# A change to a kernel

A Trainium2 kernel in raw Bass. Each change is traced through the code before it is run; then its result is given, and at the end why.

## The inputs

From the reference program:

~~~python
D_MODEL = 1024
BATCH = 1
SEQ = 256
DEPTH = 2
CHUNK = 64
N_MIXERS = 2
N_GLA_LAYERS = (DEPTH + 1) // 2
N_LRU_LAYERS = DEPTH // 2
EPS = 1e-6
GLA_HEADS = 4
GLA_DK = D_MODEL // 2 // GLA_HEADS
GLA_DV = D_MODEL // GLA_HEADS
GLA_QK = GLA_HEADS * GLA_DK
GLA_VD = GLA_HEADS * GLA_DV
GLA_GATE_RANK = 16
GLA_GATE_TAU = 16.0
GLA_IN = 2 * GLA_QK + 2 * GLA_VD + GLA_GATE_RANK
LRU_WIDTH = D_MODEL
LRU_BLOCKS = 4
LRU_BLOCK_W = LRU_WIDTH // LRU_BLOCKS
CONV_W = 4
LRU_C = 8.0
N_EXPERTS = 16
N_GROUPS = 4
EXPERTS_PER_GROUP = N_EXPERTS // N_GROUPS
TOP_K = 2
D_EXPERT = 512
DEPTH_2 = 1
GRID_W = 64
CTX_LEN = 256
CONV_W_2 = 3
M_HEADS = 4
M_HEAD_DIM = 128
M_WIDTH = M_HEADS * M_HEAD_DIM
M_CHUNK = 64
A_HEADS = 4
A_SUB_DIM = 64
A_V_DIM = 2 * A_SUB_DIM
A_WIDTH = A_HEADS * A_V_DIM
Q_BLOCK = 128
ROPE_BASE = 10000.0
ROPE_FREQS = A_SUB_DIM // 4
S_HEADS = 8
S_HEAD_DIM = 64
S_WIDTH = S_HEADS * S_HEAD_DIM
S_GROUPS = 2
S_STATE = 128
S_CHUNK = 64
D_FF = 2816
N_BRANCH = 3
N_MOD = 6
def setup_inputs(seed=0):
    out = dict(first_inputs(seed))
    for name, value in second_inputs(seed + 1).items():
        if name != "x":
            out[name + "_2"] = value
    return out
def setup_inputs(seed=0):
    import zlib
    import numpy as np
    out = dict(_drawn_inputs(seed))
    spreads = {}
    factors = {'lru_b_r': 8.0,
     'lru_b_i': 8.0,
     'norm1_g_2': 3.977,
     'norm2_g_2': 3.55,
     'm_conv_b_2': 64.0,
     'm_igate_b_2': 48.711,
     'm_norm_g_2': 8.0,
     'a_qnorm_g_2': 8.0,
     'a_knorm_g_2': 8.0,
     'a_lambda_2': 8.0,
     'a_subln_g_2': 8.0,
     's_conv_b_2': 8.0,
     's_d_2': 64.0,
     's_norm_g_2': 6.748}
    for name, (base, spread) in spreads.items():
        noise = np.random.default_rng([zlib.crc32(name.encode()), seed]).standard_normal(out[name].shape)
        drawn = base * np.exp(spread * noise) if base else spread * noise
        out[name] = __import__('jax').numpy.asarray(drawn.astype(out[name].dtype))
    for name, factor in factors.items():
        out[name] = (out[name] * factor).astype(out[name].dtype)
    return out
~~~

## The kernel

This version passes the check below. Parts that the changes do not touch are left out, as marked.

~~~python
import math
from contextlib import ExitStack
import numpy as np
import concourse.bass as bass
from concourse import mybir
F32 = mybir.dt.float32
F32R = mybir.dt.float32r
ALU = mybir.AluOpType
ACT = mybir.ActivationFunctionType
AX = mybir.AxisListType.X
P = 128
D = 1024
KT = D // P
T = 256
TT = T // P
TC = 512
# ... lines 17 to 21 left out
M_H, A_H, S_H, SUB = 4, 4, 8, 64
# ... lines 23 to 30 left out
PLACES = 8 * P
PAIRED = 4 * P
BASES = [-3072, -2048, -1024] + [P * r for r in range(4)] + [PAIRED + 64 * r for r in range(8)] + [FEW_AT]
UNITS = (("pair", 0), ("full", 0), ("pair", 1), ("full", 1), ("pair", 2), ("full", 2), ("pair", 3),
         ("tile", 0), ("tile", 1), ("tile", 2), ("tile", 3), ("few", 0))
def ranks_of(n):
    what, i = UNITS[n]
# ... lines 38 to 40 left out
def place_tile(n):
    what, i = UNITS[n]
# ... lines 43 to 58 left out
    for n, (what, _) in enumerate(UNITS):
# ... lines 60 to 83 left out
USED_AT = {key: n for n, key in enumerate(USED)}
MOE_SPLIT = [key for key in USED if split_unit(key[0])]
NTH = {key: n for n, key in enumerate(MOE_SPLIT)}
AT = {key: n for n, key in enumerate(MOE_ORDER)}
MOD_CHUNKS = 12
RING = 6
# ... lines 90 to 99 left out
SLOT = 2048
C_ID, C_ONE, C_SGN, C_EPS, C_IOTA, C_TRI, C_RANGE, C_BACK, C_BASE, C_SLOT, C_BLK, C_ROT, C_COS, C_SIN, C_FWD, C_BWD, C_SEL, C_TALLY, C_END = np.cumsum(
    [0, 128, 128, 1, 1, 4, 16, 16, 16, 16, 9, 128, 128, 256, 256, 128, 128, 192, 16]).tolist()
def constants():
# ... lines 104 to 106 left out
    half = np.arange(P) // SUB
# ... lines 108 to 132 left out
    for q in range(4):
        for d in range(2):
# ... lines 135 to 137 left out
            for hd in range(S_H):
# ... lines 139 to 155 left out
        self.at = {}
    def __call__(self, sem, by=1):
        self.at[sem.name] = self.at.get(sem.name, 0) + by
# ... lines 159 to 161 left out
class Banks:
    def __init__(self, banks, ready, taken, turns):
        self.banks, self.ready, self.taken, self.n = banks, ready, taken, 0
# ... lines 165 to 168 left out
    def free(self, pe, b):
        filled = [n for n, at in enumerate(self.turns) if at == b]
# ... lines 171 to 178 left out
    def fill(self, pe, ahead=0):
        n = self.n + ahead
        if n == len(self.turns):
            b = self.following()
            self.free(pe, b)
            self.turns.append(b)
        return self.banks[self.turns[n]]
    def read(self, eng):
        eng.wait_ge(self.ready, self.n + 1)
# ... lines 188 to 190 left out
def build(nc, A, out):
# ... lines 192 to 199 left out
    def plan():
# ... lines 201 to 242 left out
        for j, chunk in enumerate(WITH_HEADS):
# ... lines 244 to 250 left out
        for half in range(2):
# ... lines 252 to 258 left out
            if j:
                yield "ff_down", tall(w_down, 256 * (j - 1))
        yield "ff_down", tall(w_down, 256 * (FF_PAIRS - 1))
    SLOTS = list(plan())
    OUT = [g for g, (what, _) in enumerate(SLOTS) if what in ("gla_out", "lru_out")]
    IN_SPLIT = [g for g, (what, _) in enumerate(SLOTS) if what == "gla_in"] + [g for i, g in enumerate(OUT) if i % 4]
    IN_NTH = {g: n for n, g in enumerate(IN_SPLIT)}
    IN_BY_TOKEN = IN_SPLIT[4:8]
    in_high_used = {}
# ... lines 268 to 273 stand in the diff
        def sb(name, shape):
            return ctx.enter_context(nc.sbuf_tensor(name, shape, F32))
        sems = {}
        def sem(name):
            if name not in sems:
                sems[name] = ctx.enter_context(nc.semaphore(name))
            return sems[name]
        with nc.sbuf_tensor("ring_low", [P, RING, SLOT], F32R) as ring_low:
            pass
        ring = sb("ring", [P, RING, SLOT])
# ... lines 284 to 286 left out
        with nc.sbuf_tensor("hh_low", [P, KT, TC], F32R) as hh_low:
            pass
        hh = sb("hh", [P, KT, TC])
# ... lines 290 to 295 left out
        with nc.sbuf_tensor("inv_rounded", [P, 4, TC], F32R) as inv_rounded:
# ... lines 297 to 311 left out
        pick = ctx.enter_context(nc.sbuf_tensor("pick", [P, TT, PLACES], F32R))
        put = ctx.enter_context(nc.sbuf_tensor("put", [P, 2, T], F32R))
        ident_rounded = ctx.enter_context(nc.sbuf_tensor("ident_rounded", [P, P], F32R))
        row_r_parts, row_m_parts = put[:, :, :], pick[:, 0, 0:2 * T].rearrange("p (o t) -> p o t", o=2)
        slot_rows = sb("slot_rows", [P, 2, T])
        ROOM = 28440
# ... lines 318 to 321 left out
        with nc.sbuf_tensor("parts", [P, max(MOE_PARTS, FF_PARTS)], F32R) as parts:
# ... lines 323 to 332 left out
        with nc.sbuf_tensor("work_rounded", [P, ROOM], F32R) as work_rounded:
# ... lines 334 to 336 left out
        def room(*shape, of=None):
            n = int(np.prod(shape))
            a = (work if of is None else of)[:, used[0]:used[0] + n]
            used[0] += n
            assert used[0] <= ROOM, (used, shape)
# ... lines 342 to 346 left out
        def again(at=0):
# ... lines 348 to 368 left out
        def act_banks():
            return Banks(banks[:4], sem("act_tile_ready"), sem("act_tile_taken"), act_turns)
# ... lines 371 to 383 left out
        gla_high, gla_h = room(4, D, of=work_rounded), room(KT, T, of=work_rounded)
        low_rank_parts = room(2, KT, 16, of=work_rounded)
        assert used[0] <= rows_from
# ... lines 387 to 400 left out
        r_own_parts = room(TT, 2, EXPERTS, of=work_rounded)
        assert used[0] <= r_from + KT * 4 * P
        again(moe_end)
        he_of = lambda b: hh[:, 4 + 2 * b:6 + 2 * b, T:TC]
        def th_at(n, b):
            return hh[:, 0, T:T + P] if UNITS[n][0] == "few" else hh[:, 2 * b:2 * b + 2, T:TC]
        def he_at(n, b):
            return hh[:, 4, T:T + P] if UNITS[n][0] == "few" else he_of(b)
        def y_part(n, o, m):
            return hh_low[:, 2 + o, T:TC] if UNITS[n][0] == "few" else inv_rounded[:, 2 * o + m, :]
# ... lines 411 to 413 left out
        assert used[0] <= ROOM - 1024
# ... lines 415 to 422 left out
        base2 = used[0]
# ... lines 424 to 430 left out
        hb_low = room(6, TC, of=work_rounded)
        again(x_at)
        hb_low_end = room(8, TC, of=work_rounded)
        again(qm_at)
        low_high, hb_high = room(2, D, of=work_rounded), room(KT, TC, of=work_rounded)
        inv_high = inv_rounded.rearrange("p (b a) t -> p b (a t)", b=2)
        assert used[0] <= upper
        assert upper + 9 * TC <= ROOM - 1024
        z_i, z_f, z_sp, z_e, z_inc, z_ir, z_fs, z_ms, z_one = [room(TC) for _ in range(9)]
# ... lines 440 to 445 left out
        assert used[0] <= ROOM - 1024
        again(base2)
        a_t, a_u, a_p0, a_p1, a_pt, a_o = room(TC), room(TC), room(TC), room(TC), room(2, 4, T), room(4, T)
        a_st = cond_t[:, 0:16].rearrange("p (b n) -> p b n", b=2)
        s_pad, _, s_x, s_xt = room(8, 2, 258), room(4, T), room(8, TC), room(4, 512)
        s_z = y_s
        s_zt = room(4, T)
        assert used[0] <= upper
# ... lines 454 to 457 left out
        again(base2)
        s_y, s_qm, s_e0, s_e1 = room(4, T), room(2, 4, T), room(4, T), room(4, T)
        s_e = ((s_e0, s_e1), tuple(s_xt[:, 2 * d:2 * d + 2, :].rearrange("p a (b t) -> p (a b) t", b=2) for d in range(2)))
        s_masked = (s_qm, hh[:, :, 0:T].rearrange("p (d a) t -> p d a t", d=2))
# ... lines 462 to 467 left out
        g_th = room(24, T)
        again(upper)
        merged_low = [room(4, T, of=work_rounded)]
        again(upper + 8 * T)
        merged_low.append(room(4, T, of=work_rounded))
        again(FF_PARTS)
        merged_high = room(8, T, of=work_rounded)
# ... lines 475 to 481 left out
        gla_y_low = room(KT, T, of=work_rounded)
        again(16424)
        lru_y_low = room(KT, T, of=work_rounded)
# ... lines 485 to 488 left out
        landed = [sem(f"slot_landed{i}") for i in range(RING)]
# ... lines 490 to 493 left out
        marks = {}
# ... lines 495 to 526 left out
        for hd in range(S_H):
# ... lines 528 to 531 left out
        def ring_half(n, b, of=ring):
            g = SPLIT[n]
            w = of[:, g % RING, :].rearrange("p (k n) -> p k n", k=KT)
            return w[:, 4 * b:4 * b + 4, :] if g in BY_TOKEN else w[:, :, b * P:(b + 1) * P]
        def high_half(n, b):
            return (inv_high if n % 2 else low_high)[:, b].rearrange("p (k n) -> p k n",
                                                                      k=4 if SPLIT[n] in BY_TOKEN else KT)
        def halves_of(n, b):
            return high_half(n, b), ring_half(n, b, of=ring_low)
        def hb_part(o, k):
            if not o:
                return hb_high[:, k, :].rearrange("p (s t) -> p s t", s=2)
# ... lines 544 to 549 stand in the diff
            return w[:, 4 * b:4 * b + 4, :] if g in IN_BY_TOKEN else w[:, :, b * P:(b + 1) * P]
        def in_high_half(n, b):
            tile = gla_high[:, 2 * (n % 2) + b, :]
            return tile.rearrange("p (k n) -> p k n", k=4 if IN_SPLIT[n] in IN_BY_TOKEN else KT)
        def out_part(o, which):
            return (gla_y_low, lru_y_low)[which] if o else gla_h
        def in_halves_of(n, b):
            return in_high_half(n, b), in_ring_half(n, b, of=ring_low)
        block = ctx.enter_context(nc.Block())
        @block.tensor
        def _(pe):
            c = Count()
            to_act, to_dve = act_banks(), dve_banks()
            slot = [0]
            def weights(what, kt):
                g = slot[0]
                assert SLOTS[g][0] == what, (g, SLOTS[g][0], what)
                pe.wait_ge(landed[g % RING], 16 * (g // RING + 1))
                slot[0] += 1
                return ring[:, g % RING, :].rearrange("p (k n) -> p k n", k=kt)
            def free_slot(sem_, value, back=1):
                freed[slot[0] - back] = (sem_, value)
            def close(banks_, ins):
                ins.then_inc(banks_.ready, 1)
                banks_.step()
            def linear(what, to, rhs, n, kt=KT, tiles=2, first=False, after={}):
                w = weights(what, kt)
# ... lines 577 to 585 left out
                free_slot(to.ready, to.n)
            def by_token(what, to, src, tiles):
                w = weights(what, KT)
# ... lines 589 to 593 left out
                free_slot(to.ready, to.n)
            def split_linear(to, streams):
                n = SPLIT_NTH[slot[0]]
                slot[0] += 1
                for m in range(2):
# ... lines 599 to 602 left out
                    for k in range(KT):
                        if n == 0 and m == 0:
                            pe.wait_ge(sem("hb_low"), k + 1)
                        for i, (a_, b_) in enumerate(PASSES):
# ... lines 607 to 609 left out
                    high_used[n, m] = (to.ready, to.n)
                free_slot(to.ready, to.n)
            def split_by_token(to):
                n = SPLIT_NTH[slot[0]]
                slot[0] += 1
                for t in range(4):
                    ps = to.fill(pe)
                    for k in range(KT):
# ... lines 618 to 620 left out
                        for i, (a_, b_) in enumerate(PASSES):
# ... lines 622 to 624 left out
                high_used[n, 0] = high_used[n, 1] = (to.ready, to.n)
                free_slot(to.ready, to.n)
            def in_linear(to, h_of):
                n = IN_NTH[slot[0]]
                slot[0] += 1
                for m in range(2):
# ... lines 631 to 633 left out
                    for k in range(KT):
                        for i, (a_, b_) in enumerate(PASSES):
# ... lines 636 to 638 left out
                    in_high_used[n, m] = (to.ready, to.n)
                free_slot(to.ready, to.n)
            def in_by_token(to, h_of):
                n = IN_NTH[slot[0]]
                slot[0] += 1
                for t in range(TT):
                    ps = to.fill(pe)
                    for k in range(KT):
# ... lines 647 to 649 left out
                        for i, (a_, b_) in enumerate(PASSES):
# ... lines 651 to 653 left out
                in_high_used[n, 0] = in_high_used[n, 1] = (to.ready, to.n)
                free_slot(to.ready, to.n)
            def norm_sum(parts, n, lhs=lambda k: ones, each=None, squared=False):
# ... lines 657 to 659 left out
                for k, part in enumerate(parts):
# ... lines 661 to 686 left out
            def mod_chunk(which, i, between=None):
# ... lines 688 to 698 left out
                free_slot(to_act.ready, to_act.n, back=2)
                free_slot(to_act.ready, to_act.n)
# ... lines 701 to 722 left out
            h = lambda k: hh[:, k, T:TC]
            token = lambda k, t: hh[:, k, t * P:(t + 1) * P]
            hb = lambda k: hh[:, k, :]
            def residual_out(what, rhs, which, j):
                w = weights(what, KT)
# ... lines 728 to 733 left out
                free_slot(to_dve.ready, to_dve.n)
            def residual_split(which, j):
                n = IN_NTH[slot[0]]
# ... lines 737 to 834 left out
            def experts(layer):
# ... lines 836 to 839 left out
                def router_chunks(count):
                    if summed[0] == 0:
                        pe.wait_ge(sem("cond_apart"), 1)
                    for n in range(summed[0], summed[0] + count):
                        for half in range(2):
# ... lines 845 to 850 left out
                            free_slot(sem("mod_used"), c(sem("mod_used")))
# ... lines 852 to 929 left out
                def whole_at(key, kt):
                    g = MOE_AT[layer] + AT[key]
                    pe.wait_ge(landed[g % RING], 16 * (g // RING + 1))
# ... lines 933 to 1123 left out
                for n, key in enumerate(MOE_ORDER):
                    assert SLOTS[slot[0]] == ("moe", (layer, *key))
                    if split_unit(key[0]):
                        freed[slot[0]] = (sem("low_ready"), lows0 + NTH[key[:3]] + 1)
                    else:
                        freed[slot[0]] = (sem("parts_used"), base + USED_AT[key[:3]] + 1)
# ... lines 1130 to 1203 left out
            def half_linear(rhs, n, m):
                if m == 0:
                    held[:] = weights("u", KT), slot[0] - 1
# ... lines 1207 to 1211 left out
                if m == 1:
                    freed[g] = (to_act.ready, to_act.n)
# ... lines 1214 to 1230 left out
            def spread(to, *rows):
                ps = to.fill(pe)
                for i, (tile, n, r) in enumerate(rows):
# ... lines 1234 to 1279 left out
            def a_scores(n):
                hd, t = n // 2, n % 2
                for sub in range(2):
                    rows = slice(SUB * sub, SUB * sub + SUB)
# ... lines 1284 to 1286 left out
                    marks["a_score", 2 * n + sub] = to_act.n
# ... lines 1288 to 1339 left out
            def s_rows(step):
# ... lines 1341 to 1344 left out
                for i, (hd, d) in enumerate(((step - 1, 1), (step, 0))):
                    for o in range(2) if 0 <= hd < S_H else ():
# ... lines 1347 to 1352 left out
            def s_values(step):
# ... lines 1354 to 1356 left out
                elif 4 <= step < S_H:
                    pe.wait_ge(sem("s_out"), step - 3)
                pe.wait_ge(sem("s_w"), min(2 * step + 1, 2 * S_H))
                for i in range(4):
                    for hd, d in ((step - 1, 1), (step, 0)):
                        if 0 <= hd < S_H:
                            st = S_ORDER[d][i]
                            at = slice(0, T) if i < 3 else (slice(P, T), slice(0, P))[d]
                            rows = slice(64 * (hd % 2), 64 * (hd % 2) + 64)
                            ins = pe.matmul(s_out_bank(hd)[rows, at], s_xd[:, d, st, hd * 64:(hd + 1) * 64],
# ... lines 1367 to 1372 stand in the diff
            for step in range(S_H + 1):
                if step == 0:
# ... lines 1375 to 1381 stand in the diff
                for y in (y_m, y_a, y_s):
                    if half == 0 and y is y_a:
                        for g in range(2):
                            norm_sum([sq_s[:, 2 * g, :], sq_s[:, 2 * g + 1, :]], T)
                    if half == 0 and y is y_s:
                        pe.wait_ge(sem("branches"), 1)
                    linear("branch", to_dve, lambda k: y[:, k, :], T, kt=4, tiles=4,
                           after={2: 6, 3: 8} if half == 0 and y is y_m else {})
            ff_used.clear()
            def split(what, kt):
                g, n = slot[0], len(ff_used)
                assert SLOTS[g][0] == what
                pe.wait_ge(sem("low_ready"), LOWS + n + 1)
                freed[g] = (sem("low_ready"), LOWS + n + 1)
                slot[0] += 1
                return [w_parts[:, n % 3, o].rearrange("p (k n) -> p k n", k=kt) for o in range(2)]
            for j in range(4):
                w = split("w_out", KT)
                for m in range(2):
                    ps = to_dve.fill(pe)
                    for k in range(KT):
                        if j == 0 and m == 0:
                            pe.wait_ge(sem("merged_low"), k + 1)
                        for i, (a_, b_) in enumerate(PASSES):
# ... lines 1406 to 1409 left out
                ff_used.append((to_dve.ready, to_dve.n))
# ... lines 1411 to 1417 left out
            def up(what, first=False):
                w = split(what, KT)
                for m in range(2):
                    ps = to_act.fill(pe)
                    for k in range(KT):
                        if first and m == 0:
                            pe.wait_ge(sem("h_split"), k + 1)
                        for i, (a_, b_) in enumerate(PASSES):
# ... lines 1426 to 1428 left out
                ff_used.append((to_act.ready, to_act.n))
# ... lines 1430 to 1462 left out
            assert slot[0] == len(SLOTS)
        @block.sync
        def _(sp):
            def reuse(g):
                if g >= RING:
                    sm, value = freed[g - RING]
                    sp.wait_ge(sm, value)
            def load(g, src, kt, n):
                sp.dma_start(ring[:, g % RING, :].rearrange("p (k n) -> p k n", k=kt), src).then_inc(landed[g % RING], 16)
            experts_at = {}
            sp.wait_ge(sem("cleared"), 1)
            for g, (what, arg) in enumerate(SLOTS):
# ... lines 1475 to 1479 left out
                if what != "moe":
# ... lines 1481 to 1498 left out
            for half in range(2):
                for t in range(TT):
                    at = slice(half * 512, (half + 1) * 512)
# ... lines 1502 to 1508 left out
        def _(act):
# ... lines 1510 to 1514 left out
            def take(dst, src=None, func=ACT.Identity, n=T, parts=P, done=None, **kw):
                ps = tiles.read(act)
                view = ps[0:parts, 0:n] if src is None else src(ps)
                act.activation(dst, view, func, **kw).then_inc(tiles.taken, 1)
                tiles.step()
                if done is not None:
                    act.wait_ge(tiles.taken, tiles.n)
# ... lines 1522 to 1524 left out
            def inverse(count, n=T, at=0, load=True, bias=eps):
# ... lines 1526 to 1528 left out
                ins = act.activation(lnt[:, 0:n], ps[:, 0:n], ACT.Ln, bias=bias, scale=1.0 / count)
# ... lines 1530 to 1532 left out
                a(act.activation(inv[:, inv_n[0] % 4, at:at + n], lnt[:, 0:n], ACT.Exp, scale=-0.5), s["norm_inv"])
                inv_n[0] += 1
            def inverses(n, count):
                log_tables()
                first = inv_n[0]
                for i in range(n):
                    ps = tiles.read(act)
                    act.activation(inv[:, (first + i) % 4, 0:T], ps[:, 0:T], ACT.Ln, bias=eps, scale=1.0 / count)                        .then_inc(tiles.taken, 1)
                    tiles.step()
                for i in range(n):
                    act.wait_ge(tiles.taken, tiles.n - n + 1 + i)
                    at = inv[:, (first + i) % 4, 0:T]
                    act.activation(at, at, ACT.Exp, scale=-0.5).then_inc(s["norm_inv"], 1)
                    c(s["norm_inv"])
                inv_n[0] += n
            def squares(dst, ready):
                for k in range(KT):
                    act.wait_ge(*ready(k))
                    act.activation(dst(k), x[:, k, :], ACT.Square).then_inc(sem("sq_ready"), 1)
            def shift_in(shift):
                for k in range(KT):
                    act.wait_ge(sem("h_scaled"), c(sem("h_scaled")))
                    act.activation(hh[:, k, T:TC], hh[:, k, T:TC], ACT.Identity, bias=shift[:, k:k + 1])\
                        .then_inc(sem("h_ready"), 1)
                    c(sem("h_ready"))
            def high_half_in(n, b):
# ... lines 1559 to 1561 left out
                if b == 0:
                    act.wait_ge(landed[g % RING], 16 * (g // RING + 1))
                if n >= 2:
                    act.wait_ge(*high_used[n - 2, b])
                act.activation(high_half(n, b), ring_half(n, b), ACT.Identity).then_inc(sem("half_high"), 1)
# ... lines 1567 to 1573 left out
            def in_high_halves(n):
                g = IN_SPLIT[n]
                act.wait_ge(landed[g % RING], 16 * (g // RING + 1))
                for b in range(2):
                    if n >= 2:
                        act.wait_ge(*in_high_used[n - 2, b])
                    act.activation(in_high_half(n, b), in_ring_half(n, b), ACT.Identity).then_inc(sem("in_half_high"), 1)
            residual_in = lambda which: lambda k: (sem("dve_tile_taken"), marks["residual", which, k])
            put_taken = lambda layer: lambda k: (sem("put_taken"), KT * layer + k + 1)
            def out_highs(which, src, ready, chunks=()):
                for half in range(2):
                    act.wait_ge(ready, half + 1)
                    at = slice(4 * half, 4 * half + 4)
                    act.activation(out_part(0, which)[:, at, :], src[:, at, :], ACT.Identity).then_inc(sem("y_high"), 1)
# ... lines 1588 to 1606 left out
            a(act.activation(cond_t[:, :], cols[:, 0:24], ACT.Tanh, scale=0.5), sem("cond_tanh"))
# ... lines 1608 to 1617 left out
            act.activation(low_rank_parts[:, 0], w_lr[:, :, :], ACT.Identity).then_inc(sem("low_rank_high"), 1)
# ... lines 1619 to 1642 left out
            a(act.activation(g_l, g_l, ACT.Exp, scale=-1.0 / 16), sem("gla_decay"))
# ... lines 1644 to 1650 left out
            act.activation(sq[:, :, T:TC], hh[:, :, 0:T], ACT.Square).then_inc(s["norm_sq"], 1)
# ... lines 1652 to 1663 left out
            a(act.activation(sq[:, 0:4, T:TC], g_g[:, 0:4, :], ACT.Tanh, scale=0.5), sem("gla_tanh"))
            for j in range(6, 8):
                take(g_g[:, j, :], done=j == 7 or None)
            a(act.activation(sq[:, 4:8, T:TC], g_g[:, 4:8, :], ACT.Tanh, scale=0.5), sem("gla_tanh"))
# ... lines 1668 to 1670 left out
            def experts(layer):
# ... lines 1672 to 1693 left out
                def high(n, kind, half):
                    i, g = NTH[n, kind, half], MOE_AT[layer] + AT[n, kind, half, 0]
                    act.wait_ge(landed[g % RING], 16 * (g // RING + 1))
# ... lines 1697 to 1720 left out
                def y_copy(n):
# ... lines 1722 to 1724 left out
                    for m in range(Y_HALVES[n]):
                        act.activation(y_part(n, 0, m), y_bank(n, m), ACT.Identity).then_inc(sem("y_copied"), 1)
# ... lines 1727 to 1734 left out
                act.activation(h_nat[:, 0], hh[:, :, T:TC], ACT.Identity).then_inc(sem("h_nat_high"), 1)
# ... lines 1736 to 1797 left out
            for dst, b in ((l_r, 24), (l_i, 32)):
                for m in range(8):
                    take(dst[:, m, :], func=ACT.Tanh, scale=0.5, bias=misc[:, b + m:b + m + 1])
            act.wait_ge(sem("lru_log"), 1)
            a(act.activation(l_a, l_r, ACT.Exp))
            a(act.activation(l_m, l_r, ACT.Tanh, scale=-1.0), sem("lru_am"))
# ... lines 1804 to 1808 left out
            def gelu_tanh(half):
                act.wait_ge(sem("lru_cubic"), half + 1)
                at = slice(4 * half, 4 * half + 4)
                a(act.activation(l_r[:, at, :], l_r[:, at, :], ACT.Tanh, scale=0.7978845608028654), sem("lru_gelu"))
# ... lines 1813 to 1819 left out
            for _ in BEFORE_LRU_OUT:
# ... lines 1821 to 1829 left out
            for k in range(KT):
                act.wait_ge(sem("h_ready"), c.now(sem("h_ready")) - KT + k + 1)
                act.activation(hb_high[:, k, :], hh[:, k, :], ACT.Identity).then_inc(sem("hb_high"), 1)
# ... lines 1833 to 1836 left out
            take(lnt[:, 0:T], func=ACT.Ln, bias=eps, scale=1.0 / D, done=True)
            a(act.activation(x_inv, lnt[:, 0:T], ACT.Exp, scale=-0.5), sem("x_inv"))
# ... lines 1839 to 1854 left out
            for j in range(4):
# ... lines 1856 to 1859 left out
                for i in range(8) if j == 0 else ():
                    act.wait_ge(sem("m_conv"), i + 1)
                    if i < 4:
                        a(act.activation(m_pad[:, i, 1, 0:T], m_x[:, i, T:TC], ACT.Tanh, scale=0.5), sem("m_tanh"))
                    else:
                        a(act.activation(m_pad[:, i, :, 0:T], m_x[:, i, :].rearrange("p (s t) -> p s t", s=2), ACT.Tanh,
                                         scale=0.5), sem("m_tanh"))
            for j in range(4):
                take(m_o[:, j, :], func=ACT.Tanh, scale=0.5)
# ... lines 1869 to 1873 left out
            def m_floor(n):
                if n >= 2:
                    act.wait_ge(sem("m_read"), n - 1)
                take(m_rc[:, 3 * (n % 2), :], func=ACT.Exp, scale=-1.0, done=True)
# ... lines 1878 to 1902 left out
            spare = [slot_of([g_th[:, j, :] for j in (2 * i, 2 * i + 1)], func=ACT.Tanh, scale=0.5)
# ... lines 1904 to 1906 left out
            def a_exps(n):
                for sub in range(2):
                    act.wait_ge(sem("a_max"), 2 * n + sub + 1)
                    take(a_p[n % 2][sub], a_two, func=ACT.Exp, bias=a_st[:, n % 2, 2 + sub:3 + sub], scale=SUB ** -0.5,
                         accum_out=a_st[:, n % 2, 4 + sub:5 + sub])
                marks["a_exp", n] = tiles.n
            a_exps(0)
            for hd in range(A_H):
                for t in range(TT):
# ... lines 1916 to 1920 left out
                    elif n + 1 < 2 * A_H:
# ... lines 1922 to 1927 left out
            for j in range(8):
                act.wait_ge(sem("s_conv"), j + 1)
                if j < 6:
                    a(act.activation(s_pad[:, j, :, 0:T], s_x[:, j, :].rearrange("p (s t) -> p s t", s=2), ACT.Tanh,
                                     scale=0.5), sem("s_tanh"))
                else:
                    a(act.activation(s_pad[:, j, 1, 0:T], s_x[:, j, T:TC], ACT.Tanh, scale=0.5), sem("s_tanh"))
                if j == 6:
                    spare.pop(0)()
            a(act.activation(s_zt, s_z, ACT.Tanh, scale=0.5), sem("s_ztanh"))
            spare.pop(0)()
            inverse(P)
            act.preload_act_table_set("exp_and_others")
            for t in range(4):
                take(s_xt[:, t, :], n=512)
            marks["s_xt"] = tiles.n
            def s_exps(step):
                for hd, d in ((step - 1, 1), (step, 0)):
                    if 0 <= hd < S_H:
                        act.wait_ge(sem("s_least"), 2 * hd + d + 1)
                        r = 64 + 32 * d + hd
# ... lines 1949 to 1960 stand in the diff
                if n is None or n >= ENDS:
                    return
                g = ff0 + n
                act.wait_ge(landed[g % RING], 16 * (g // RING + 1))
                if n >= 3:
                    act.wait_ge(*ff_used[n - 3])
                act.activation(w_parts[:, n % 3, 0, :], ring[:, g % RING, :], ACT.Identity)\
                    .then_inc(sem("high_ready"), 1)
            for n in range(2):
                high(n)
            for k in range(KT):
                act.wait_ge(sem("merged"), k + 1)
                act.activation(merged_high[:, k, :], g_acc[:, k, :], ACT.Identity).then_inc(sem("merged_high"), 1)
# ... lines 1974 to 1981 left out
            for k in range(KT):
                act.wait_ge(sem("h_scaled"), c(sem("h_scaled")))
                act.activation(h_parts[:, 0, k, :], hh[:, k, T:TC], ACT.Identity, bias=mods[:, 2, 24 + k:25 + k])\
                    .then_inc(sem("h_high"), 1)
            high(6)
            for i in range(FF_PAIRS):
# ... lines 1988 to 1993 left out
                for q in range(2):
                    act.wait_ge(sem("ff_conv"), 4 * i + 2 + q + 1)
                    a(act.activation(f_th[:, q, :], f_c[:, 2 + q, :], ACT.Tanh, scale=0.5), sem("ff_tanh"))
# ... lines 1997 to 2001 left out
        def _(dve):
# ... lines 2003 to 2016 left out
            def take():
                return tiles.read(dve)
# ... lines 2019 to 2028 left out
            mul, add, sub, mx = ALU.mult, ALU.add, ALU.subtract, ALU.max
# ... lines 2030 to 2044 left out
            def take_mod(which, i):
                ps = take()
                at = slice(4 * i, 4 * i + 4)
# ... lines 2048 to 2062 left out
            def norm(gain):
                i = inverse()[:, 0:T]
                for k in range(KT):
                    dve.scalar_tensor_tensor(out=hh[:, k, T:TC], in0=x[:, k, :], scalar=gain[:, k:k + 1], in1=i,
                                             op0=mul, op1=mul).then_inc(sem("h_scaled"), 1)
            def in_low_halves(n):
                for b in range(2):
                    dve.wait_ge(sem("in_half_high"), 2 * n + b + 1)
                    dve.tensor_tensor(in_ring_half(n, b, of=ring_low), in_ring_half(n, b),
                                      in_high_half(n, b).bitcast(F32), sub).then_inc(sem("in_half_low"), 1)
            def out_lows(which, src):
                for half in range(2):
                    dve.wait_ge(sem("y_high"), 2 * which + half + 1)
                    at = slice(4 * half, 4 * half + 4)
                    dve.tensor_tensor(out_part(1, which)[:, at, :], src[:, at, :], out_part(0, which)[:, at, :].bitcast(F32), sub)\
# ... lines 2078 to 2080 left out
            def low_in(high, shift, before):
                for k in range(KT):
                    dve.wait_ge(sem("h_rounded"), before + k + 1)
                    dve.scalar_tensor_tensor(out=hh_low[:, k, T:TC], in0=hh[:, k, T:TC], scalar=shift[:, k:k + 1],
                                             in1=high[:, k, :].bitcast(F32), op0=add, op1=sub)\
# ... lines 2086 to 2095 left out
            tt(low_rank_parts[:, 1], w_lr[:, :, :], low_rank_parts[:, 0].bitcast(F32), sub, done=sem("low_rank_parts"))
# ... lines 2097 to 2109 left out
            tt(g_z, g_z, g_l, sub)
            in_low_halves(3)
            for j in range(4):
                for n in range(CHUNKS):
                    at = slice(n * 64, (n + 1) * 64)
# ... lines 2115 to 2117 left out
            for j in range(4):
                lc = g_l[:, j, :].rearrange("p (n t) -> p n t", n=CHUNKS)
                tt(lc, lc, g_gam[:, j, :].unsqueeze(2).to_broadcast([P, CHUNKS, 64]), sub,
                   done=sem("gla_rest") if j == 3 else s["dve_step"])
            in_low_halves(5)
            input_turned(hh[:, :, 0:T])
# ... lines 2124 to 2189 left out
            def experts(layer):
# ... lines 2191 to 2193 left out
                dve.wait_ge(sem("act_tile_ready"), marks["logits", layer])
# ... lines 2195 to 2254 left out
                def picks(first, last):
                    for t in range(TT):
                        to, of = pick[:, t, first:last], numbers[:, first:last]
# ... lines 2258 to 2279 left out
                def low(n, kind, half):
                    i = NTH[n, kind, half]
                    dve.wait_ge(sem("high_ready"), lows0 + i + 1)
                    dve.tensor_tensor(moe_w[:, i % 3, 1, :], ring[:, (MOE_AT[layer] + AT[n, kind, half, 0]) % RING, :],
                                      moe_w[:, i % 3, 0, :].bitcast(F32), sub).then_inc(sem("low_ready"), 1)
# ... lines 2285 to 2302 left out
                def he_low(n):
                    for b in range(TILES_OF[n]):
                        dve.wait_ge(sem("he_high"), splits0 + SPLIT_BEFORE[n] + b + 1)
                        dve.tensor_tensor(he_t[:, b, 1, :], unit_bank(n, "up", b)[:, :], he_t[:, b, 0, :].bitcast(F32),
                                          sub).then_inc(sem("he_split"), 1)
# ... lines 2308 to 2320 left out
                def x_low(n):
                    i = UNITS[n][1]
                    dve.wait_ge(sem("x_high"), 4 * layer + i + 1)
                    dve.tensor_tensor(x_split[:, i % 2, 1], x_tile[:, :, i * P:(i + 1) * P],
                                      x_split[:, i % 2, 0].bitcast(F32), sub).then_inc(sem("x_split"), 1)
# ... lines 2326 to 2338 left out
                tt(r_own_parts[:, :, 1, :], own, r_own_parts[:, :, 0, :].bitcast(F32), sub, done=sem("combine"))
                dve.wait_ge(sem("h_nat_high"), layer + 1)
                v(dve.tensor_tensor(h_nat[:, 1], hh[:, :, T:TC], h_nat[:, 0].bitcast(F32), sub), sem("h_nat_low"))
# ... lines 2342 to 2498 left out
            for k in range(KT):
                dve.wait_ge(sem("hb_high"), k + 1)
                dve.tensor_tensor(hb_part(1, k), hh[:, k, :].rearrange("p (s t) -> p s t", s=2),
                                  hb_part(0, k).bitcast(F32), sub).then_inc(sem("hb_low"), 1)
# ... lines 2503 to 2582 left out
            tt(row_r_parts[:, 1, :], row_r, row_r_parts[:, 0, :].bitcast(F32), sub)
            tt(row_m_parts[0:64, 1, :], row_m[0:64, :], row_m_parts[0:64, 0, :].bitcast(F32), sub, done=sem("row_parts"))
# ... lines 2585 to 2661 left out
            def lambda_in():
                gain(5, 2, 32, col("norm2_g_2", 0, 8))
                dve.wait_ge(sem("a_lam_exp"), 1)
                tt(misc[:, 44:45], misc[:, 43:44], misc[:, 42:43], sub)
                ts(misc[:, 44:45], misc[:, 44:45], -LAM_INIT, None, add)
            def a_most(n):
                for sub_ in range(2):
                    m = 2 * n + sub_
                    dve.wait_ge(sem("act_tile_ready"), marks["a_score", m])
# ... lines 2671 to 2687 left out
            for hd in range(A_H):
                for t in range(TT):
                    n = 2 * hd + t
                    if n + 1 < 2 * A_H:
                        if n:
                            dve.wait_ge(sem("act_tile_ready"), marks["a_pt", n - 1])
# ... lines 2694 to 2728 left out
            def s_least(step):
                for i, (hd, d) in enumerate(((step - 1, 1), (step, 0))):
                    if 0 <= hd < S_H:
# ... lines 2732 to 2736 left out
            def s_weights(step):
                for hd, d in ((step - 1, 1), (step, 0)):
                    if 0 <= hd < S_H:
                        dve.wait_ge(sem("s_exp"), 8 * hd + 4 * d + 4)
                        tt(s_e[hd % 2][d], s_e[hd % 2][d], s_masked[hd // 4][:, d], mul, done=sem("s_w"))
            def s_out(hd):
                j = hd // 2
                rows = slice(64 * (hd % 2), 64 * (hd % 2) + 64)
# ... lines 2745 to 2747 left out
                    stt(s_y[:, j, :], s_x[:, j, T:TC], misc[:, 56 + j:57 + j], s_y[:, j, :], mul, add)
                    stt(s_y[:, j, :], s_y[:, j, :], 0.5, s_z[:, j, :], mul, mul)
                    tt(sq_s[:, j, :], s_y[:, j, :], s_y[:, j, :], mul, done=s["norm_sq"] if j % 2 else s["dve_step"])
            s_masks(0)
            s_least(0)
            s_masks(1)
            dve.wait_ge(sem("act_tile_taken"), marks["s_xt"])
            for d in range(2):
                for st in range(4):
# ... lines 2757 to 2770 stand in the diff
                    i = inverse()
                    for j in (2 * g, 2 * g + 1):
                        stt(y_s[:, j, :], s_y[:, j, :], col("s_norm_g_2", j), i[:, 0:T], mul, mul,
                            done=sem("branches") if j == 3 else s["dve_step"])
            ff0 = len(SLOTS) - ENDS
            def low(n):
                if n is None or n >= ENDS:
                    return
                dve.wait_ge(sem("high_ready"), LOWS + n + 1)
                dve.tensor_tensor(w_parts[:, n % 3, 1, :], ring[:, (ff0 + n) % RING, :],
                                  w_parts[:, n % 3, 0, :].bitcast(F32), sub).then_inc(sem("low_ready"), 1)
            def low_of_merged(k):
                dve.wait_ge(sem("merged_high"), k + 1)
                dve.tensor_tensor(merged_part(1, k), g_acc[:, k, :], merged_part(0, k).bitcast(F32), sub)\
                    .then_inc(sem("merged_low"), 1)
            for half in range(2):
                for br in range(3):
                    if (half, br) == (0, 1):
                        s_normed()
                    for j in range(4):
# ... lines 2791 to 2795 left out
                        ins = dve.scalar_tensor_tensor(out=o, in0=g_th[:, 8 * br + 4 * half + j, :], scalar=1.0, in1=ps[:, 0:T], op0=add,
# ... lines 2797 to 2816 left out
            for k in range(KT):
                dve.wait_ge(sem("h_high"), k + 1)
                dve.scalar_tensor_tensor(out=h_parts[:, 1, k, :], in0=hh[:, k, T:TC], scalar=mods[:, 2, 24 + k:25 + k],
                                         in1=h_parts[:, 0, k, :].bitcast(F32), op0=add, op1=sub)\
                    .then_inc(sem("h_split"), 1)
            low(6)
            for i in range(FF_PAIRS):
# ... lines 2824 to 2832 left out
                for q in range(2):
# ... lines 2834 to 2839 left out
                    tt(f_parts[:, 1, i % 2, q, :], f_he[:, i % 2, q, :], f_parts[:, 0, i % 2, q, :].bitcast(F32), sub,
# ... lines 2841 to 2872 left out
~~~

## The check

Each version is built for the chip and then run in the instruction-level simulator with its race detector on. The run must end, and the outputs must be finite and agree with the reference within bounds. A version can fail by a data race, a semaphore race, a deadlock, NaN or inf, wrong values, a read of memory that it has not written, or a refusal by the build. The simulator fills memory that was never written with NaN and refuses most reads of bytes that still belong to an earlier tile.

## Change 1, to the kernel above

~~~diff
--- before.py
+++ after.py
@@ -268,6 +268,7 @@
     MOE_AT = [next(i for i, (what, arg) in enumerate(SLOTS) if what == "moe" and arg[0] == layer) for layer in range(2)]
     SPLIT = [g for g, (what, _) in enumerate(SLOTS) if what == "u"][:12]
     SPLIT_NTH = {g: n for n, g in enumerate(SPLIT)}
+    MERGE_SPLIT = [g for g, (what, _) in enumerate(SLOTS) if what == "u"][-7:]
     BY_TOKEN = SPLIT[4:8]
     freed, high_used = {}, {}
     with ExitStack() as ctx:
@@ -544,6 +545,16 @@
             if k < 6:
                 return hb_low[:, k, :].rearrange("p (s t) -> p s t", s=2)
             return hb_low_end[:, 2 * k - 12:2 * k - 10, 0:T]
+        def merge_ring_half(n, b, of=ring):
+            g = MERGE_SPLIT[n]
+            return of[:, g % RING, :].rearrange("p (k n) -> p k n", k=KT)[:, :, b * P:(b + 1) * P]
+        merge_high_first = work_rounded[:, base2 + 5120 + 4128:base2 + 5120 + 4128 + KT * P]\
+            .rearrange("p (k n) -> p k n", k=KT)
+        latent_high = pick.rearrange("p t (j n) -> p (t j) n", n=T)
+        def merge_high(b, k):
+            if b == 0:
+                return merge_high_first[:, k, :]
+            return inv_rounded[:, k // 2, T + P * (k % 2):T + P * (k % 2) + P]
         def in_ring_half(n, b, of=ring):
             g = IN_SPLIT[n]
             w = of[:, g % RING, :].rearrange("p (k n) -> p k n", k=KT)
@@ -1367,6 +1378,23 @@
                                             s_e[hd % 2][d][:, st, at], start=d == 0 and i == 0, stop=d == 1 and i == 3,
                                             skip_group_check=True)
                 ins.then_inc(sem("s_values"), 1)
+            def merge_linear(n):
+                assert slot[0] == MERGE_SPLIT[n]
+                slot[0] += 1
+                for m in range(2):
+                    pe.wait_ge(sem("merge_low"), 2 * n + m + 1)
+                    w_low = merge_ring_half(n, m, of=ring_low)
+                    ps = to_act.fill(pe)
+                    for k in range(KT):
+                        pe.matmul(ps[:, 0:T], merge_high(m, k), latent_high[:, k, :], start=k == 0, stop=False)
+                        pe.matmul(ps[:, 0:T], w_low[:, k, :], latent_high[:, k, :], start=False, stop=False)
+                    for k in range(KT):
+                        if n == 0 and m == 0:
+                            pe.wait_ge(sem("latent_low"), k + 1)
+                        ins = pe.matmul(ps[:, 0:T], merge_high(m, k), hh_low[:, k, T:TC], start=False, stop=k == KT - 1)
+                    close(to_act, ins)
+                    marks["merge_used", n, m] = to_act.n
+                free_slot(to_act.ready, to_act.n)
             s_products(0)
             s_products(1)
             s_rows(0)
@@ -1375,7 +1403,11 @@
                     spare.pop(0)()
                 if step < S_H:
                     s_rows(step + 1)
+                if step == 0:
                     spare.pop(0)()
+                    marks["latent_read"] = to_act.n
+                elif step < S_H:
+                    merge_linear(step - 1)
                 s_values(step)
             marks["merge"] = to_act.n
             for half in range(2):
@@ -1949,12 +1981,36 @@
                         for st in range(4):
                             e = s_e[hd % 2][d][:, st, :]
                             act.activation(e, e, ACT.Exp, bias=col_c[:, st, r:r + 1]).then_inc(sem("s_exp"), 1)
+            def merge_high_half(n, b):
+                if n >= len(MERGE_SPLIT):
+                    return
+                g = MERGE_SPLIT[n]
+                if b == 0:
+                    act.wait_ge(landed[g % RING], 16 * (g // RING + 1))
+                if n:
+                    act.wait_ge(sem("act_tile_ready"), marks["merge_used", n - 1, b])
+                if b == 0:
+                    act.activation(merge_high_first, merge_ring_half(n, b), ACT.Identity).then_inc(sem("merge_high"), 1)
+                else:
+                    act.activation(inv_rounded[:, :, T:TC].rearrange("p a (b n) -> p a b n", b=2),
+                                   merge_ring_half(n, b).rearrange("p (a b) n -> p a b n", b=2), ACT.Identity)\
+                        .then_inc(sem("merge_high"), 1)
             s_exps(0)
+            for half in range(2):
+                at = slice(4 * half, 4 * half + 4)
+                act.activation(latent_high[:, at, :], hh[:, at, T:TC], ACT.Identity).then_inc(sem("latent_high"), 1)
+            for b in range(2):
+                merge_high_half(0, b)
             for step in range(S_H + 1):
                 if step < S_H:
                     s_exps(step + 1)
-                    for _ in range(2 if step == 0 else 1):
+                if step == 0:
+                    for _ in range(2):
                         spare.pop(0)()
+                elif step < S_H:
+                    for m in range(2):
+                        take(g_th[:, 2 * (step + 4) + m, :], func=ACT.Tanh, scale=0.5)
+                        merge_high_half(step, m)
             inverses(2, 256)
             ff0 = len(SLOTS) - ENDS
             def high(n):
@@ -2757,14 +2813,41 @@
                     xt = s_xt[:, st, :].rearrange("p (h n) -> p h n", h=S_H)
                     dt = col_dt[:, st, 64 + 32 * d:64 + 32 * d + S_H].unsqueeze(2).to_broadcast([P, S_H, 64])
                     tt(s_xd[:, d, st, :].rearrange("p (h n) -> p h n", h=S_H), xt, dt, mul, done=sem("s_xd"))
+            def merge_low_half(n, b):
+                if n >= len(MERGE_SPLIT):
+                    return
+                dve.wait_ge(sem("merge_high"), 2 * n + b + 1)
+                if b == 0:
+                    ins = dve.tensor_tensor(merge_ring_half(n, b, of=ring_low), merge_ring_half(n, b),
+                                            merge_high_first.bitcast(F32), sub)
+                else:
+                    pairs = lambda w: w.rearrange("p (a b) n -> p a b n", b=2)
+                    ins = dve.tensor_tensor(pairs(merge_ring_half(n, b, of=ring_low)), pairs(merge_ring_half(n, b)),
+                                            inv_rounded[:, :, T:TC].bitcast(F32)
+                                            .rearrange("p a (b n) -> p a b n", b=2), sub)
+                ins.then_inc(sem("merge_low"), 1)
+            def latent_lows():
+                dve.wait_ge(sem("latent_high"), 2)
+                dve.wait_ge(sem("act_tile_ready"), marks["latent_read"])
+                for k in range(KT):
+                    dve.tensor_tensor(hh_low[:, k, T:TC], hh[:, k, T:TC], latent_high[:, k, :].bitcast(F32), sub)\
+                        .then_inc(sem("latent_low"), 1)
             for step in range(S_H + 1):
                 s_weights(step)
                 if step > 1:
                     s_out(step - 2)
                 elif step == 1:
                     dve.wait_ge(sem("s_values"), 1)
+                if step:
+                    merge_low_half(step, 0)
                 if step < S_H:
                     s_least(step + 1)
+                if step == 0:
+                    merge_low_half(0, 0)
+                    merge_low_half(0, 1)
+                    latent_lows()
+                else:
+                    merge_low_half(step, 1)
             s_out(S_H - 1)
             def s_normed():
                 for g in range(2):
~~~

### Trace

1. The diff, hunk by hunk.
- Setup: `MERGE_SPLIT`, the last seven "u" slots.
- Views: `merge_ring_half`; `merge_high_first` (1024 words of `work_rounded` at base2+9248); `latent_high` over `pick`; `merge_high`, whose b=1 tile is `inv_rounded[:, :, T:TC]`.
- PE: `merge_linear`, waiting on "merge_low" and "latent_low", filling `to_act` banks, setting `marks["merge_used", n, m]`.
- PE loop: steps 1..7 call `merge_linear(step - 1)`; step 0 keeps two pops and sets `marks["latent_read"]`.
- ACT: `merge_high_half`; two `latent_high` writes and halves (0,0), (0,1) before the loop; in steps 1..7, two takes, each followed by a high half of chunk `step`.
- DVE: `merge_low_half`, `latent_lows`; in the loop, from step 1 on, low half (step,0) before `s_least(step + 1)`, and (step,1) after it.

2. Chunk counts. The removed code popped twice at step 0 and once at each of steps 1..7 on ACT. The new code pops twice at step 0 and runs seven `merge_linear` calls, n = 0..6, so `MERGE_SPLIT[-7:]` has the right length. ACT writes `g_th` rows 2*(step+4)+m: step 1 gives 10, 11; step 4 gives 16, 17; step 7 gives 22, 23, the last of `room(24, T)`. The PE assertion `slot[0] == MERGE_SPLIT[n]` guards the slot order. Counts agree.

3. Does `merge_high_first` overlap live data? From `base2`: a_t, a_u, a_p0, a_p1 take 2048 words, a_pt 2048, a_o 1024, total 5120. `s_pad` takes 8*2*258 = 4128. The next `room(4, T)` is the one bound to `_`, 1024 words, equal to KT*P. The second overlay, s_y 1024 + s_qm 2048 + s_e0 1024 + s_e1 1024 = 5120, ends before `s_pad`. Among printed names the hole is free; lines 454 to 457 and 462 to 467 are left out.

4. Is the b=1 half laid out consistently? ACT writes "p a (b n)" over columns 256..511 from "(a b) n", so k = 2a+b. PE reads `inv_rounded[:, k // 2, T + P * (k % 2):...]`: k=5 gives row 2, columns 384..511. DVE uses the same pairing. `inverses(2, 256)` writes columns 0:T only, disjoint. This layout closes.

5. Does `latent_high` destroy rows that PE still needs? It covers all of `pick`, and `row_m_parts` is `pick[:, 0, 0:2 * T]`. That view is filled on partitions 0:64 only, while the S-branch exponent uses r = 64 + 32*d + hd. S rows thus point to `row_r_parts`, which is in `put`; the body of `s_rows` is left out. No overlap is shown.

6. Does `latent_lows` overwrite the latent too early? It overwrites `hh[:, k, T:TC]` through `hh_low`. It waits for `latent_high` ≥ 2, so both ACT reads are complete, and for `act_tile_ready` ≥ `marks["latent_read"]`, set after both step 0 pops. PE's first use of `hh_low` waits `latent_low` ≥ k+1. The later products read only `latent_high` and `hh_low`. `s_masked` uses columns 0:T of `hh`. Closed.

7. Is the ring slot reused safely? PE's `free_slot(to_act.ready, to_act.n)` comes after both halves. PE waited on "merge_low" for each half, DVE waited on "merge_high" before that, so ACT and DVE have read the slot before the value that frees it. Closed.

8. Does step 0 progress? ACT runs `s_exps(0)`, two latent writes, then halves (0,0) and (0,1), leaving merge_high = 2. These need only the landing of MERGE_SPLIT[0], hence the release of a slot six places back, consumed before the two chunks of step 0 and those ahead of them. DVE at step 0 runs `s_weights(0)`, then `s_least(1)`, then `merge_low_half(0, 0)` waiting merge_high ≥ 1 and `merge_low_half(0, 1)` waiting ≥ 2. Both are satisfied. `s_least(1)` precedes them, so ACT's `s_exps(1)` can pass and its step 0 pops follow. PE reaches latent_read. Step 0 passes.

9. Does step 1 progress? Values of "s_least": ACT waits `2 * hd + d + 1`. `s_least(0)` handles (0,0), value 1. `s_least(1)` handles (0,1) and (1,0), values 2 and 3. `s_least(2)` handles (1,1) and (2,0), values 4 and 5. The increment line of `s_least` is left out, but one increment for each (hd, d) is what those consecutive wait values count.

ACT at step 1: `s_exps(step + 1)` is `s_exps(2)`, first waiting s_least ≥ 4. Only after it come `take(g_th[:, 10, :])` and `merge_high_half(1, 0)`, whose activation brings merge_high to 3.

DVE at step 1: `s_weights(1)` needs `s_exp` counts from `s_exps(1)`, available. No `s_out` runs; the `s_values` ≥ 1 wait is met by PE's `s_values(0)`. Then `if step: merge_low_half(step, 0)` gives n = 1, b = 0, with `dve.wait_ge(sem("merge_high"), 2 * n + b + 1)`, value 3. `s_least(2)` comes below this line.

So DVE waits for merge_high = 3, which ACT issues after its wait for s_least = 4, which DVE issues after that wait. "merge_high" has no other incrementer: it stands at 2 from the two halves before the loop. The Trainium skill describes VectorE and ScalarE queues as strict FIFO, so neither engine can take its later instruction first.

10. Can PE break the cycle? PE at step 1 issues `s_rows(2)` and then `merge_linear(0)`, for which merge_low reaches 2 and latent_low reaches 8, so its two tiles can fill. Then `s_values(1)` waits `s_w` ≥ 3, which `s_weights(1)` supplies. PE increments neither "merge_high" nor "s_least". At step 2 `merge_linear(1)` waits merge_low ≥ 3 and stops too. The cycle stands irrespective of timing.

11. Remaining places. The high half (1,1) waits `marks["merge_used", 0, 1]`, reached after the second tile, and the DVE half (1,1) comes after `s_least(2)`; the b=1 halves do not form this cycle. For n = 7 both helpers return at `n >= len(MERGE_SPLIT)`. The new operands are SBUF tiles for ACT and DVE and F32R SBUF tiles for PE into PSUM, the pattern TensorE needs.

12. Weighing. The only fault found is the cycle of step 9, met on every schedule at step 1, before any output. The unseen overlays of step 3 and the `s_rows` body of step 5 are smaller uncertainties. The forecast is that the run stops with DVE waiting for merge_high 3 and ACT waiting for s_least 4.

Verdict before the run: it deadlocks (chance of passing: 4 in 100).

### Result

The version deadlocked.

~~~text
DeadlockException: Deadlock detected!
simulate(): machine quiescent with 16 timeline(s) still parked — deadlock:
  core 0 I-10925: parked on SemWait { wait: SyncWait { sync_type: semaphore, id: 117, ant_name: Some("act_tile_ready"), wait_mode: sem_ge_imm, wait_value: Some(233), wait_reg: None }, receive_overhead_ns: 0 }
  core 0 I-12609: parked on SemWait { wait: SyncWait { sync_type: semaphore, id: 173, ant_name: Some("s_least"), wait_mode: sem_ge_imm, wait_value: Some(4), wait_reg: None }, receive_overhead_ns: 8 }
  core 0 I-15824: parked on SemWait { wait: SyncWait { sync_type: semaphore, id: 237, ant_name: Some("merge_high"), wait_mode: sem_ge_imm, wait_value: Some(3), wait_reg: None }, receive_overhead_ns: 7 }
[cut]
~~~

## Trying a fix

Step 9 found this fault: ACT's `s_exps(2)` is the wait for `s_least` 4, and DVE's `merge_low_half(1, 0)`, placed above `s_least(2)`, is the wait for `merge_high` 3. The `act_tile_ready` 233 line names no engine, and the message is cut. The low half has to follow `s_least`.

~~~diff
--- before.py
+++ after.py
@@ -2839,6 +2839,4 @@
                 elif step == 1:
                     dve.wait_ge(sem("s_values"), 1)
-                if step:
-                    merge_low_half(step, 0)
                 if step < S_H:
                     s_least(step + 1)
@@ -2848,4 +2846,5 @@
                     latent_lows()
                 else:
+                    merge_low_half(step, 0)
                     merge_low_half(step, 1)
             s_out(S_H - 1)
~~~

DVE now issues `s_least(step + 1)` before either low half of that step, so `s_exps(step + 1)` can pass and ACT reaches its takes and high halves. Those takes need `merge_linear(step - 1)`, whose low halves belong to the previous DVE step. Counts and places stay the same. The remaining risk is a fault that the deadlock hid: a race or stale data in `pick`, `inv_rounded` or the hole after `s_pad`, whose other users are partly left out. Chance of passing: 77 in 100.

The patched version passed the check.

The run confirms that the cycle is gone and that no race or stale read shows behind it in the simulator; the patched version was not run on a chip. The patch cures the fault, because DVE's increments of "s_least" now come before both waits for "merge_high". It gives up only the place of `merge_low_half(step, 0)` ahead of `s_least(step + 1)`; all seven split chunks stay. The try says that the low half "has to follow `s_least`", which is stricter than the rule. In the printed lines the cycle would also open on ACT's side, with the first take and `merge_high_half(step, 0)` placed ahead of `s_exps(step + 1)`. That order was not run, and it rests on `s_rows`, whose body is partly left out.

## Why change 1 failed

The rule is in the code: of two in-order engines that signal each other, neither may wait for the other's signal ahead of the increment that the other needs before sending it. Before the change DVE's loop had no wait for a high half, so nothing printed there held `s_least(step + 1)` behind ACT's later work.

A chip would hang too (not run): the Trainium skill's TensorE page gives ACT and DVE strict FIFO queues, and its page on hangs names unsatisfiable semaphore waits as a cause.

The trace in hindsight. The forecast was right, and step 9 decided it.

The one-increment-per-pair reading of "s_least" in step 9 used a left-out line; the parked value agrees with it. Step 10 inferred where PE stops, "`merge_linear(1)` waits merge_low ≥ 3 and stops too"; the bodies of `s_rows` and `s_values` are partly left out, and the printed part of the message does not name that wait. Steps 3 and 5 also left overlays open in unseen lines. The patched version keeps those buffers and passes, so the check found no fault there.

To carry over. When a change adds a handshake between two in-order engines that already exchange a semaphore in the same loop, write both engines' waits and increments for the first steady trip in issue order. Check that neither engine waits for the new signal ahead of the increment that the other needs before sending it.
